# Tail of the MoE trunk: the last expert item's result is merged through indirect row DMAs instead of a one-hot matmul scatter

A Trainium2 kernel in raw Bass, reviewed for correctness before it was run.

## The reference

~~~python
import jax, jax.numpy as jnp
from jax import lax
import numpy as np
D_MODEL = 1024
BATCH = 1
SEQ = 256
DEPTH = 2
CONV_DIM = D_MODEL // 2
CONV_WIDTH = 31
POOL_WINDOWS = (2, 4, 8, 16)
N_POOL_GROUPS = len(POOL_WINDOWS)
POOL_DIM = D_MODEL // 2
POOL_GROUP_DIM = POOL_DIM // N_POOL_GROUPS
POOL_GROUP_OUT = D_MODEL // N_POOL_GROUPS
IN_SPLITS = (CONV_DIM, 2 * CONV_DIM, 2 * CONV_DIM + POOL_DIM, 2 * CONV_DIM + POOL_DIM + D_MODEL)
IN_COLS = 2 * CONV_DIM + POOL_DIM + 2 * D_MODEL
D_FF = 2816
N_EXPERTS = 8
TOP_K = 2
D_FF_EXPERT = 3584
RMS_EPS = 1e-6
LN_EPS = 1e-5
kernel_name = "hybrid_conv_pool_gated_moe_trunk"
def rms_norm(x, g):
    xf = x.astype(jnp.float32)
    y = xf * lax.rsqrt(jnp.mean(xf * xf, axis=-1, keepdims=True) + RMS_EPS)
    return (y * g.astype(jnp.float32)).astype(x.dtype)
def layer_norm(x, g, b):
    xf = x.astype(jnp.float32)
    mu = jnp.mean(xf, axis=-1, keepdims=True)
    xc = xf - mu
    var = jnp.mean(xc * xc, axis=-1, keepdims=True)
    y = xc * lax.rsqrt(var + LN_EPS) * g.astype(jnp.float32) + b.astype(jnp.float32)
    return y.astype(x.dtype)
def swiglu(h, w_gate, w_up, w_down):
    return (jax.nn.silu(h @ w_gate) * (h @ w_up)) @ w_down
def conformer_conv(a, b, dw, dw_b, ln_g, ln_b, w_conv_out):
    u = a * jax.nn.sigmoid(b)
    u = lax.conv_general_dilated(
        u, dw[:, None, :].astype(u.dtype), window_strides=(1,),
        padding=[(CONV_WIDTH - 1, 0)],
        dimension_numbers=("NWC", "WIO", "NWC"),
        feature_group_count=u.shape[-1]) + dw_b
    u = jax.nn.silu(layer_norm(u, ln_g, ln_b))
    return u @ w_conv_out
def multiscale_pool(p, w_pool, pool_scale):
    B, S, _ = p.shape
    pf = p.astype(jnp.float32).reshape(B, S, N_POOL_GROUPS, POOL_GROUP_DIM)
    cs = jnp.cumsum(pf, axis=1)
    pos = jnp.arange(S, dtype=jnp.int32)
    deltas = []
    for g, w in enumerate(POOL_WINDOWS):
        csg = cs[:, :, g]
        prev = jnp.pad(csg, ((0, 0), (w, 0), (0, 0)))[:, :S]
        count = jnp.minimum(pos + 1, w).astype(jnp.float32)[:, None]
        deltas.append((csg - prev) / count - pf[:, :, g])
    d = jnp.stack(deltas, axis=2).astype(p.dtype)
    y = jnp.einsum("bsgc,gco->bsgo", d, w_pool).reshape(B, S, D_MODEL)
    return y * pool_scale
def hybrid_mixer(h, w_in, conv_dw, conv_dw_b, conv_ln_g, conv_ln_b, w_conv_out,
                 w_pool, pool_scale, w_out):
    proj = h @ w_in
    a, b, p, gc, gp = jnp.split(proj, IN_SPLITS, axis=-1)
    yc = conformer_conv(a, b, conv_dw, conv_dw_b, conv_ln_g, conv_ln_b, w_conv_out)
    yp = multiscale_pool(p, w_pool, pool_scale)
    merged = jax.nn.sigmoid(gc) * yc + jax.nn.sigmoid(gp) * yp
    return merged @ w_out
def moe_ffn(h, router_w, w_gate, w_up, w_down):
    B, S, D = h.shape
    t = h.reshape(B * S, D)
    logits = (t @ router_w).astype(jnp.float32)
    top_v, top_i = lax.top_k(logits, TOP_K)
    top_p = jax.nn.softmax(top_v, axis=-1)
    comb = jnp.sum(jax.nn.one_hot(top_i, N_EXPERTS, dtype=jnp.float32) * top_p[..., None],
                   axis=1).astype(h.dtype)
    y = jnp.zeros_like(t)
    for e in range(N_EXPERTS):
        y = y + comb[:, e:e + 1] * swiglu(t, w_gate[e], w_up[e], w_down[e])
    return y.reshape(B, S, D)
def setup_inputs(seed: int = 0) -> dict:
    key = jax.random.key(seed)
    ks = iter(jax.random.split(key, 32))
    n_dense = (DEPTH + 1) // 2
    n_moe = DEPTH // 2
    f32 = jnp.float32
    def nrm(shape, scale):
        return jax.random.normal(next(ks), shape, f32) * scale
    def gain(shape):
        return 1.0 + 0.02 * jax.random.normal(next(ks), shape, f32)
    return {
        "x": nrm((BATCH, SEQ, D_MODEL), 1.0),
        "mix_norm": gain((DEPTH, D_MODEL)),
        "w_in": nrm((DEPTH, D_MODEL, IN_COLS), D_MODEL ** -0.5),
        "conv_dw": nrm((DEPTH, CONV_WIDTH, CONV_DIM), CONV_WIDTH ** -0.5),
        "conv_dw_b": nrm((DEPTH, CONV_DIM), 0.02),
        "conv_ln_g": gain((DEPTH, CONV_DIM)),
        "conv_ln_b": nrm((DEPTH, CONV_DIM), 0.02),
        "w_conv_out": nrm((DEPTH, CONV_DIM, D_MODEL), CONV_DIM ** -0.5),
        "w_pool": nrm((DEPTH, N_POOL_GROUPS, POOL_GROUP_DIM, POOL_GROUP_OUT), POOL_GROUP_DIM ** -0.5),
        "pool_scale": gain((DEPTH, D_MODEL)),
        "w_out": nrm((DEPTH, D_MODEL, D_MODEL), D_MODEL ** -0.5),
        "ffn_norm": gain((DEPTH, D_MODEL)),
        "dense_w_gate": nrm((n_dense, D_MODEL, D_FF), D_MODEL ** -0.5),
        "dense_w_up": nrm((n_dense, D_MODEL, D_FF), D_MODEL ** -0.5),
        "dense_w_down": nrm((n_dense, D_FF, D_MODEL), D_FF ** -0.5),
        "router_w": nrm((n_moe, D_MODEL, N_EXPERTS), D_MODEL ** -0.5),
        "moe_w_gate": nrm((n_moe, N_EXPERTS, D_MODEL, D_FF_EXPERT), D_MODEL ** -0.5),
        "moe_w_up": nrm((n_moe, N_EXPERTS, D_MODEL, D_FF_EXPERT), D_MODEL ** -0.5),
        "moe_w_down": nrm((n_moe, N_EXPERTS, D_FF_EXPERT, D_MODEL), D_FF_EXPERT ** -0.5),
        "final_norm": gain((D_MODEL,)),
    }
def reference(x, mix_norm, w_in, conv_dw, conv_dw_b, conv_ln_g, conv_ln_b, w_conv_out,
              w_pool, pool_scale, w_out, ffn_norm, dense_w_gate, dense_w_up, dense_w_down,
              router_w, moe_w_gate, moe_w_up, moe_w_down, final_norm):
    for layer in range(DEPTH):
        h = rms_norm(x, mix_norm[layer])
        x = x + hybrid_mixer(h, w_in[layer], conv_dw[layer], conv_dw_b[layer],
                             conv_ln_g[layer], conv_ln_b[layer], w_conv_out[layer],
                             w_pool[layer], pool_scale[layer], w_out[layer])
        h = rms_norm(x, ffn_norm[layer])
        i = layer // 2
        if layer % 2 == 0:
            x = x + swiglu(h, dense_w_gate[i], dense_w_up[i], dense_w_down[i])
        else:
            x = x + moe_ffn(h, router_w[i], moe_w_gate[i], moe_w_up[i], moe_w_down[i])
    return rms_norm(x, final_norm)
_drawn_inputs = setup_inputs
def setup_inputs(seed=0):
    import zlib
    import numpy as np
    out = dict(_drawn_inputs(seed))
    spreads = {}
    factors = {}
    for name, (base, spread) in spreads.items():
        noise = np.random.default_rng([zlib.crc32(name.encode()), seed]).standard_normal(out[name].shape)
        drawn = base * np.exp(spread * noise) if base else spread * noise
        out[name] = __import__('jax').numpy.asarray(drawn.astype(out[name].dtype))
    for name, factor in factors.items():
        out[name] = (out[name] * factor).astype(out[name].dtype)
    return out
~~~

## The kernel before

This version passed the check below.

Parts that the change does not touch are left out, as marked.

~~~python
from contextlib import ExitStack
import numpy as np
import concourse.bass as bass
from concourse import mybir
ALU = mybir.AluOpType
ACT = mybir.ActivationFunctionType
AX_X = mybir.AxisListType.X
F32 = mybir.dt.float32
F32R = mybir.dt.float32r
I32 = mybir.dt.int32
P = 128
UNIT = 2048
RAW = 7
RMS_EPS, LN_EPS = 1e-6, 1e-5
SPLIT = 3
OVER = 3
TABLE = 1 + 8 + OVER + 1
NOWHERE = -1000.0
class Seen:
    def __init__(self, per_item):
        self.per_item, self.n, self.item = per_item, {}, None
    def at(self, sem, n):
# ... lines 23 to 27 left out
def trunk_kernel(nc, x, mix_norm, w_in, conv_dw, conv_dw_b, conv_ln_g, conv_ln_b, w_conv_out, w_pool, pool_scale,
                 w_out, ffn_norm, dense_w_gate, dense_w_up, dense_w_down, router_w, moe_w_gate, moe_w_up,
                 moe_w_down, final_norm, out):
    _, S, D = x.shape
    L = w_in.shape[0]
    TAPS, CD = conv_dw.shape[1:]
    GROUPS, GD, GO = w_pool.shape[1:]
    FD = dense_w_gate.shape[2]
    E, _, FE = moe_w_gate.shape[1:]
    TB = S // P
    KD = D // P
    CC = CD // P
    N = 512
    PAD = TAPS - 1
    WINDOWS = (2, 4, 8, 16)
    REACH = max(WINDOWS)
    PRODS = 6
    SHARED = 15
    PRODUCTS = [(1, j) for j in range(TAPS)] + [(3, j) for j in range(SHARED)]
    DVE_TAPS = [(0, j) for j in range(TAPS)]
# ... lines 48 to 63 left out
    CONV_STEPS = len(DVE_TAPS) + 3
    FC = FE // N
    DC = FD // N
# ... lines 67 to 77 left out
    GATES = 3 * CD
# ... lines 79 to 97 left out
    MIXER = 2 * 7 + 1 + 2 + 4
    STREAM = mixer_units(0) + dense_units() + mixer_units(1)
    U0 = len(STREAM)
    UI = FC * 6
# ... lines 102 to 112 left out
    PER_ITEM = dict(hi_ready=UI, lo_ready=UI, unit_used=UI, silu_ready=FC, act_ready=FC,
# ... lines 114 to 116 left out
    PLACES = RAW + 3
    OFTEN = {p: turn for turn, first in ((0, 0), (4, 4)) for p in (first, first + 9, first + 17, first + 25, first + 34)}
# ... lines 119 to 123 left out
    FIRST, PIECES = 2, 4
# ... lines 125 to 141 left out
    FIRST_TURN = [0, 1, 2] * 2 + [0, 1, 2, 3] * 9
    TURN = [0, 1, 2, 3] * 4 + [0, 1, 2] * 2 + [0, 1, 2, 3] * 5
# ... lines 144 to 160 left out
    xn_rows = nc.dram_tensor("xn_rows", [S, D], F32).ap()
    sums = nc.dram_tensor("sums", [S + P, D], F32).ap()
    with ExitStack() as ctx:
        def sb(name, shape, dt=F32):
            return ctx.enter_context(nc.sbuf_tensor(name, shape, dt))
        def sem(name):
            return ctx.enter_context(nc.semaphore(name))
# ... lines 168 to 236 left out
        SLOT_ROW, MINUS_SLOT_ROW, NEXT_SHARE, SHARE = (small[:, i:i + 1] for i in range(8, 12))
# ... lines 238 to 256 left out
        bank = [ctx.enter_context(nc.psum_tensor(f"bank{i}", [P, N], F32)) for i in range(8)]
# ... lines 258 to 275 left out
        uT_done, uT_ready, conv_step = sem("uT_done"), sem("uT_ready"), sem("conv_step")
        prod_ready, prod_added = sem("prod_ready"), sem("prod_added")
        pooled_done, dT_hi_ready, dT_ready = sem("pooled_done"), sem("dT_hi_ready"), sem("dT_ready")
        mean_done, centred, centred_sq, var_done = sem("mean_done"), sem("centred"), sem("centred_sq"), sem("var_done")
        std_ready, normed, silu_conv = sem("std_ready"), sem("normed"), sem("silu_conv")
        cT_ready = sem("cT_ready")
        yp_merged, yc_gated, merged_ready = sem("yp_merged"), sem("yc_gated"), sem("merged_ready")
        silu_ready, act_ready = sem("silu_ready"), sem("act_ready")
        actT_landed, actT_hi, actT_ready = sem("actT_landed"), sem("actT_hi"), sem("actT_ready")
        y_hi_ready, y_ready = sem("y_hi_ready"), sem("y_ready")
        rw_hi_ready, rw_ready, xn_hi_ready = sem("rw_hi_ready"), sem("rw_ready"), sem("xn_hi_ready")
        gate_copied, gate_gathered = sem("gate_copied"), sem("gate_gathered")
        logits_done, diff_ready, probs_ready = sem("logits_done"), sem("diff_ready"), sem("probs_ready")
        logits_copied, logits_turned, pad_ready = sem("logits_copied"), sem("logits_turned"), sem("pad_ready")
        mask_ready, rank_done, total_done, tables_ready = sem("mask_ready"), sem("rank_done"), sem("total_done"), sem("tables_ready")
        xn_ready, xn_stored, x_stored = sem("xn_ready"), sem("xn_stored"), sem("x_stored")
        onehot_ready, index_done, index_ready = sem("onehot_ready"), sem("index_done"), sem("index_ready")
        found_ready, current_ready, y_scaled = sem("found_ready"), sem("current_ready"), sem("y_scaled")
        scattered, rows_landed, sums_landed = sem("scattered"), sem("rows_landed"), sem("sums_landed")
        tokT_landed, tokT_hi_ready, tokT_ready = sem("tokT_landed"), sem("tokT_hi_ready"), sem("tokT_ready")
        spreadT_landed, spreadT_ready = sem("spreadT_landed"), sem("spreadT_ready")
        scatter_done, scatter_added = sem("scatter_done"), sem("scatter_added")
        class MixerBanks:
            def __init__(self, low, high, x0, x1):
                self.low, self.high, self.x = low, high, x0 + x1
                self.u = x0
                self.mean, self.var = x0
                self.acc = self.pooled = x1
                self.yp = (x1, high)
                self.yc = (x0, low)
                self.merged = (high[0], x1[0], high[1], x1[1])
# ... lines 307 to 316 left out
        DENSE = DenseBanks(*MIX0.following())
        MIX1 = MixerBanks(*DENSE.following())
        R_LOW, R_HIGH, R_X0, R_X1 = MIX1.following()
        R_X = R_X0 + R_X1
        LOGITS_T, LOGITS, RANK, TOTAL = R_HIGH[0], R_HIGH[1], 3, R_HIGH[1]
        FIRST_TURNED = (6, 7, 2, 3)
# ... lines 323 to 329 left out
        V_MIX, V_FFN, V_CB, V_LG, V_LB = 0, 16, 32, 40, 48
        EARLY_ROWS, LATE_ROWS = 16, 40
        block = ctx.enter_context(nc.Block())
        @block.sync
        def _(sp):
            seen = Seen(PER_ITEM)
            def load(n, unit):
                blocks, width, source = unit[:3]
                slot, _, before = where(n, seen.item is not None)
                if before is not None:
                    sp.wait_ge(lo_ready, seen.at(lo_ready, pieces(before + 1)))
                elif slot >= RAW:
                    sp.wait_ge(unit_used, U0 - 2)
                dst = place[slot][:, 0:blocks * width].rearrange("p (k n) -> p k n", k=blocks)
                if isinstance(source, tuple):
                    half = width // 2
                    sp.dma_start(dst[:, :, 0:half], source[0]()).then_inc(raw_landed[slot], 16)
                    sp.dma_start(dst[:, :, half:], source[1]()).then_inc(raw_landed[slot], 16)
                elif len(unit) == 4:
                    dst = dst.rearrange("p k (s n) -> p k s n", s=unit[3])
                    for i in range(unit[3]):
                        sp.dma_start(dst[:, :, i, :], source()[:, :, i, :]).then_inc(raw_landed[slot], 16)
                else:
                    sp.dma_start(dst, source()).then_inc(raw_landed[slot], 16)
            def load_pieces(n, unit):
                dst = place[n][:, :].rearrange("p (k s n) -> p k s n", k=PIECES, s=unit[3])
                for k in range(PIECES):
                    sp.dma_start(dst[:, k, :, :], unit[2]()[:, k, :, :]).then_inc(piece_landed[PIECES * n + k], 16)
            def load_x(h):
                half = slice(h * N, (h + 1) * N)
                sp.dma_start(xs[:, :, half], x[0].rearrange("(b p) d -> p b d", p=P)[:, :, half]).then_inc(x_landed[h], 16)
            for n in range(FIRST):
                load_x(n)
# ... lines 363 to 371 left out
            seen.item = None
            sp.wait_ge(tables_ready, 1)
            n_items = sp.value_load(items[0:1, 0:1], min_val=E, max_val=E + OVER)
            with sp.If(n_items > E):
                with sp.Fori(E, n_items) as i:
                    seen.item = i
                    e = sp.value_load(items[0:1, bass.ds(i - (E - 1), 1)], min_val=0, max_val=E - 1)
                    for j, unit in enumerate(item_units(e)):
                        load(U0 + j, unit)
            sp.wait_ge(scattered, n_items * 16)
            for b in range(TB):
                sp.dma_start(xs[:, b, :], sums[b * P:(b + 1) * P, :]).then_inc(sums_landed, 16)
            for b in range(TB):
                sp.wait_ge(left_ready, b + 1)
                sp.dma_start(out[0, b * P:(b + 1) * P, 0:N], xs[:, b, 0:N]).then_inc(out_stored, 16)
            sp.wait_ge(out_stored, 16 * 2 * TB)
        def run_items(eng, seen, unit, item):
            base = dict(seen.n)
            item(0)
            for name, n in seen.n.items():
                assert n - base.get(name, 0) in (0, PER_ITEM.get(name, 0)), name
            def loop_body(i):
                seen.n = dict(base)
                seen.item, unit[0] = i, U0
                item(i)
            with eng.Fori(1, E) as i:
# ... lines 398 to 407 left out
        def _(pool):
# ... lines 409 to 420 left out
            step(pool.memset(mean_w[:, :], 1.0 / CD))
            pool.memset(small[:, 12:13], 0.0).then_inc(consts_ready, 1)
            def inverse_root():
                pool.wait_ge(meansq_ready, seen.next(meansq_ready))
                pool.tensor_tensor(small[:, 6:8], small[:, 2:4], small[:, 4:6], ALU.pow).then_inc(rstd_ready, 1)
            for g, w in enumerate(WINDOWS):
                pool.memset(band_0[:, g, w - 1:], 1.0 / w)
# ... lines 428 to 430 left out
                for band, cols in ((band_0, P + REACH), (band_1, P)):
# ... lines 432 to 435 left out
                    step(pool.tensor_tensor(band[:, g, 0:P], band[:, g, 0:P], ident[:, :], ALU.subtract))
            pool.memset(small[:, 12:13], 0.0).then_inc(consts_ready, 1)
            inverse_root()
            def router_constants():
# ... lines 440 to 457 left out
                step(pool.memset(comb_of[:, :], 0.0))
                pool.memset(small[:, 12:13], 0.0).then_inc(consts_ready, 1)
            for l in range(L):
                for c, first, n, before_this in ADDS:
# ... lines 462 to 469 left out
                for h in range(2):
                    for b in range(TB):
                        pool.wait_ge(gates_ready, seen.next(gates_ready))
                        part = gate_p[:, b, h * N:(h + 1) * N]
                        pool.tensor_tensor(part, part, row_gain[:, h * N:(h + 1) * N], ALU.mult).then_inc(gate_p_scaled, 1)
                if l == L - 1:
                    router_constants()
                for _ in range(2 if l == 0 else 1):
                    inverse_root()
            pool.wait_ge(rstd_ready, L + 2)
            for b in range(TB):
                pool.tensor_scalar(xn[b], xs[:, b, :], small[:, 6 + b:7 + b], None, ALU.mult).then_inc(xn_ready, 1)
            def gate_opened():
                pool.tensor_tensor(small[:, 15:16], small[:, 14:15], small[:, 14:15], ALU.add).then_inc(gate_passed, 1)
            def fetch_rows():
                pool.indirect_dma_start(tok_rows, None, xn_rows, bass.IndirectOffsetOnAxis(ap=next_rows[:, 1:2], axis=0),
                                        bounds_check=S - 1).then_inc(rows_landed, 16)
            def item(i):
                pool.wait_ge(gate_passed, seen.at(gate_passed, 1))
                pool.wait_ge(y_scaled, seen.next(y_scaled, 2))
                gate_opened()
                pool.indirect_dma_start(sums, bass.IndirectOffsetOnAxis(ap=current_row[:, 0:1], axis=0), y_rows, None,
                                        bounds_check=S + P - 1, compute_op=ALU.add).then_inc(scattered, 16)
                pool.wait_ge(gate_passed, seen.next(gate_passed, 2))
                pool.wait_ge(index_ready, seen.next(index_ready))
                gate_opened()
                fetch_rows()
            pool.wait_ge(xn_stored, 16 * TB)
            pool.wait_ge(x_stored, 16 * TB)
            gate_opened()
            seen.next(index_ready)
            run_items(pool, seen, [0], item)
            inverse_root()
        @block.scalar
        def _(act):
            seen = Seen(PER_ITEM)
            unit = [0]
            def split_to(n):
                while unit[0] < n:
                    u = unit[0]
                    slot, landed, _ = where(u, seen.item is not None)
                    act.wait_ge(raw_landed[slot], seen.at(raw_landed[slot], landed))
                    old = released_by(u, seen.item is not None)
                    if old is not None:
                        act.wait_ge(unit_used, seen.at(unit_used, old + 1))
                    elif u >= SPLIT:
                        act.wait_ge(unit_used, U0 + 2)
                    width = unit_width(u)
                    act.activation(w_hi[split_place(u, seen.item is not None)][:, 0:width], place[slot][:, 0:width], ACT.Copy).then_inc(hi_ready, 1)
                    unit[0] += 1
            def rstd(b):
                return small[:, 6 + b:7 + b]
            def sum_of_squares(b):
                act.activation(junk, xs[:, b, :], ACT.Square, accum_out=small[:, b:b + 1]).then_inc(sumsq_ready, 1)
                act.wait_ge(sumsq_ready, seen.next(sumsq_ready))
            def operand_block(k, dst, gain, block_of):
                scale = 1.0 if gain is None else vecs[:, gain + k:gain + k + 1]
                act.activation(dst(k), block_of(k), ACT.Copy, scale=scale).then_inc(hT_hi_ready, 1)
            def operand(h, dst, gain, banks):
                for k in range(4 * h, 4 * h + 4):
# ... lines 530 to 545 left out
            def gate_half(done, s, banks):
                dst, c = (gate_c, gate_p)[s // 2], (s % 2) * N
                act.wait_ge(unit_used, seen.at(unit_used, done))
                for b in range(TB):
                    act.activation(dst[:, b, c:c + N], bank[banks[b]][:, :], ACT.Sigmoid, scale=rstd(b)).then_inc(gates_ready, 1)
            def normed_input(U, gain, banks, before_gates=False):
                split_to(U + 2)
                operand(0, hT_of, gain, banks)
# ... lines 554 to 681 left out
            U = MIXER
# ... lines 683 to 719 left out
            def gathered_hi():
                for k in range(KD):
# ... lines 722 to 724 left out
                    act.activation(tokT_hi[:, k, :], bank[6 + k // 4][:, (k % 4) * P:(k % 4 + 1) * P], ACT.Copy,
                                   scale=vecs[:, g:g + 1]).then_inc(tokT_hi_ready, 1)
            def rows_of_item():
                act.wait_ge(unit_used, seen.at(unit_used, U0))
                act.wait_ge(current_ready, seen.next(current_ready))
                if seen.item is not None:
                    act.wait_ge(scattered, seen.at(scattered, 0))
                for h in range(2):
                    rows = xs[:, 0, h * N:(h + 1) * N] if seen.item is None else bank[4 + h][:, :]
                    act.activation(y_rows[:, h * N:(h + 1) * N], rows, ACT.Copy, scale=SHARE).then_inc(y_scaled, 1)
            def item_hidden_hi(slot=0):
                act.wait_ge(actT_landed, seen.next(actT_landed))
                act.activation(act_hi[:, slot, :, :], bank[2][:, :].rearrange("p (f t) -> p f t", f=4), ACT.Copy).then_inc(actT_hi, 1)
            act.wait_ge(unit_used, U0 + 2)
            for b in range(TB):
                act.activation(gate_rows[:, b * N:(b + 1) * N], bank[R_LOW[b]][:, :], ACT.Copy, scale=rstd(b)).then_inc(gate_copied, 1)
            first_hi()
            act.wait_ge(diff_ready, seen.next(diff_ready))
            act.activation(pair[:, 4, :], pair[:, 3, :], ACT.Sigmoid).then_inc(probs_ready, 1)
            act.activation(pair[:, 5, :], pair[:, 3, :], ACT.Sigmoid, scale=-1.0).then_inc(probs_ready, 1)
            act.activation(pair[:, 6, :], pair[:, 3, :], ACT.Silu)
            seen.next(tokT_landed, 2)
            act.wait_ge(xn_stored, 16 * TB)
            used_before = TB * (DC + 1)
            def item(i):
# ... lines 750 to 756 left out
                for c in range(FC):
# ... lines 758 to 764 left out
                    else:
                        act.wait_ge(unit_used, seen.at(unit_used, g + 2))
                    act.wait_ge(act_ready, seen.at(act_ready, used_before + c))
                    act.activation(tokA[:, 0, :], bank[0][:, :], ACT.Silu).then_inc(silu_ready, 1)
                    if first and c == 0:
                        rows_of_item()
                split_to(U0 + UI)
                item_hidden_hi(1)
            run_items(act, seen, unit, item)
            act.wait_ge(unit_used, seen.at(unit_used, U0))
            for h in range(2):
                act.activation(y_hi[:, h * N:(h + 1) * N], bank[4 + h][:, :], ACT.Copy).then_inc(y_hi_ready, 1)
            seen.item = None
            act.wait_ge(spreadT_landed, 1)
            act.activation(spreadT[:, :, :], bank[3][:, 0:TB * P].rearrange("p (b t) -> p b t", b=TB), ACT.Copy).then_inc(spreadT_ready, 1)
            for b in range(TB):
                for h in range(2):
                    act.wait_ge(scatter_added, 2 * b + h + 1)
                    act.activation((junk, tok_rows)[b][:, h * N:(h + 1) * N], xs[:, b, h * N:(h + 1) * N], ACT.Square,
                                   accum_out=small[:, 8 * h + b:8 * h + b + 1]).then_inc(sumsq_ready, 1)
            act.wait_ge(rstd_ready, seen.next(rstd_ready))
            act.wait_ge(gained, TB)
            for b in range(TB):
                act.activation(tokA[:, b, :], tokA[:, b, :], ACT.Copy, scale=rstd(b)).then_inc(right_ready, 1)
                act.wait_ge(right_ready, b + 1)
                act.dma_start(out[0, b * P:(b + 1) * P, N:], tokA[:, b, :]).then_inc(out_stored, 16)
        @block.vector
        def _(dve):
            seen = Seen(PER_ITEM)
            unit = [0]
            steps = [0]
            def step(ins):
                steps[0] += 1
                ins.then_inc(dve_step, 1)
                dve.wait_ge(dve_step, steps[0])
            def split_to(n):
                while unit[0] < n:
                    u = unit[0]
                    dve.wait_ge(hi_ready, seen.at(hi_ready, pieces(u + 1)))
                    width = unit_width(u)
                    slot, _, _ = where(u, seen.item is not None)
                    split = split_place(u, seen.item is not None)
                    dve.tensor_tensor(w_lo[split][:, 0:width], place[slot][:, 0:width],
                                      w_hi[split][:, 0:width].bitcast(F32), ALU.subtract).then_inc(lo_ready, 1)
                    unit[0] += 1
            def rstd(b):
                return small[:, 6 + b:7 + b]
            def mean_squares():
                dve.wait_ge(sumsq_ready, seen.next(sumsq_ready, TB))
                dve.tensor_scalar(small[:, 2:4], small[:, 0:2], 1.0 / D, RMS_EPS, ALU.mult, ALU.add).then_inc(meansq_ready, 1)
            def operand_block(k, hi, lo, gain, block_of):
                scale = 1.0 if gain is None else vecs[:, gain + k:gain + k + 1]
                dve.scalar_tensor_tensor(lo(k), block_of(k), scale, hi(k).bitcast(F32), ALU.mult, ALU.subtract).then_inc(hT_ready, 1)
            def operand(h, hi, lo, gain, banks):
                for k in range(4 * h, 4 * h + 4):
# ... lines 820 to 986 left out
            U = MIXER
# ... lines 988 to 1009 left out
            V = MIXER + 33
# ... lines 1011 to 1030 left out
            LG = r(T1)
# ... lines 1032 to 1079 left out
            N_OVER, HAS, SHIFT, INDEX = range(4)
# ... lines 1081 to 1105 left out
            for k in range(KD):
# ... lines 1107 to 1109 left out
                dve.scalar_tensor_tensor(tokT_lo[:, k, :], bank[FIRST_TURNED[k // 2]][:, (k % 2) * P:(k % 2 + 1) * P],
                                         vecs[:, g:g + 1], tokT_hi[:, k, :].bitcast(F32), ALU.mult,
                                         ALU.subtract).then_inc(tokT_ready, 1)
            dve.tensor_scalar(current_row[:, 0:1], SLOT_ROW, 0.0, None, ALU.add)
            dve.memset(SHARE, 0.0).then_inc(current_ready, 1)
            def combination_table():
                dve.wait_ge(probs_ready, 2)
                dve.tensor_tensor(r(T1), r(SEL1), per_e(pair[:, 4, :]), ALU.mult)
                step(dve.tensor_tensor(r(T2), r(SEL2), per_e(pair[:, 5, :]), ALU.mult))
                step(dve.tensor_tensor(combs, r(T1), r(T2), ALU.add))
                dve.tensor_reduce(over_columns(comb_of), overflow_sums(combs), AX_X, ALU.add).then_inc(tables_ready, 1)
            def gathered_lo():
                for k in range(KD):
                    if k % 4 == 0:
                        dve.wait_ge(tokT_hi_ready, seen.next(tokT_hi_ready, 4))
                    g = V_FFN + KD + k
                    dve.scalar_tensor_tensor(tokT_lo[:, k, :], bank[6 + k // 4][:, (k % 4) * P:(k % 4 + 1) * P],
                                             vecs[:, g:g + 1], tokT_hi[:, k, :].bitcast(F32), ALU.mult,
                                             ALU.subtract).then_inc(tokT_ready, 1)
            def rest_of_result():
                for h in range(2):
                    part = slice(h * N, (h + 1) * N)
                    dve.wait_ge(y_hi_ready, seen.next(y_hi_ready))
                    dve.tensor_tensor(y_lo[:, part], bank[4 + h][:, :], y_hi[:, part].bitcast(F32), ALU.subtract).then_inc(y_ready, 1)
            def add_scattered(b, column, banks):
                for h in range(2):
                    dve.wait_ge(scatter_done, seen.next(scatter_done))
                    part = xs[:, b, h * N:(h + 1) * N]
                    dve.scalar_tensor_tensor(part, bank[banks[h]][:, :], comb_of[:, bass.ds(column * TB + b, 1)], part,
                                             ALU.mult, ALU.add).then_inc(scatter_added, 1)
            def item_hidden_lo(slot=0):
                dve.wait_ge(actT_hi, seen.next(actT_hi))
                dve.tensor_tensor(act_lo[:, slot, :, :], bank[2][:, :].rearrange("p (f t) -> p f t", f=4),
                                  act_hi[:, slot, :, :].bitcast(F32), ALU.subtract).then_inc(actT_ready, 1)
            seen.next(index_done)
            def item(i):
                first = seen.item is None
                if not first:
                    split_to(U0 + 1)
                    gathered_lo()
                split_to(U0 + 3)
                for c in range(FC):
# ... lines 1152 to 1155 left out
                    if c == 2 + first:
                        dve.wait_ge(scattered, seen.next(scattered, 16))
                        dve.tensor_copy(SHARE, NEXT_SHARE)
                        dve.tensor_copy(current_row[:, 0:1], next_rows[:, 0:1]).then_inc(current_ready, 1)
                        gather_matrix(i + 2)
                        shares(i + 2).then_inc(onehot_ready, 1)
                    split_to(g + (7 if c else 6 if first else 5))
                    dve.wait_ge(silu_ready, seen.next(silu_ready))
                    dve.wait_ge(unit_used, seen.at(unit_used, g + 4))
                    dve.tensor_tensor(tokP[:, 0, :], bank[1][:, :], tokA[:, 0, :], ALU.mult).then_inc(act_ready, 1)
                    if first and c == 1:
                        combination_table()
                        dve.wait_ge(tables_ready, 1)
                        shares(1, step).then_inc(onehot_ready, 1)
                    if first and c == 2:
                        read_found(1, step)
                        next_share()
                        slot_rows(step)
                        dve.wait_ge(index_ready, 1)
                    if c == 3 + first:
                        read_found(seen.next(index_done))
                        next_share()
                        slot_rows()
                split_to(U0 + UI)
                item_hidden_lo(1)
            n_items = run_items(dve, seen, unit, item)
            gather_matrix(n_items).then_inc(onehot_ready, 1)
            rest_of_result()
            dve.wait_ge(sums_landed, 16 * TB)
            add_scattered(0, n_items, (6, 7))
            add_scattered(1, n_items, (0, 1))
            seen.item = None
            dve.wait_ge(gain_landed, 16 * (L + 1))
            dve.wait_ge(scatter_added, 2 * TB)
            for b in range(TB):
                dve.tensor_tensor(tokA[:, b, :], xs[:, b, N:], row_gain[:, N:], ALU.mult).then_inc(gained, 1)
            dve.wait_ge(sumsq_ready, seen.next(sumsq_ready, 2 * TB))
            step(dve.tensor_tensor(small[:, 2:4], small[:, 0:2], small[:, 8:10], ALU.add))
            dve.tensor_scalar(small[:, 2:4], small[:, 2:4], 1.0 / D, RMS_EPS, ALU.mult, ALU.add).then_inc(meansq_ready, 1)
            dve.wait_ge(rstd_ready, seen.next(rstd_ready))
            for b in range(TB):
                dve.scalar_tensor_tensor(xs[:, b, 0:N], xs[:, b, 0:N], rstd(b), row_gain[:, 0:N], ALU.mult,
                                         ALU.mult).then_inc(left_ready, 1)
        @block.tensor
        def _(pe):
            seen = Seen(PER_ITEM)
            def product(dst, a_hi, a_lo, b_hi, b_lo, start, stop):
                nc.tensor.matmul(dst, a_hi, b_hi, start=start, stop=False)
                nc.tensor.matmul(dst, a_hi, b_lo, start=False, stop=False)
                return nc.tensor.matmul(dst, a_lo, b_hi, start=False, stop=stop)
            def slab(U, a_hi, a_lo, banks, fresh=None, amid=None, between=None):
                for j in range(2):
                    if U:
                        pe.wait_ge(lo_ready, seen.at(lo_ready, pieces(U + j + 1)))
                    s = split_place(U + j, seen.item is not None)
                    for b, dst in enumerate(banks):
# ... lines 1212 to 1220 left out
                        if (j, b) == (0, 0) and amid is not None:
                            amid()
                    last.then_inc(unit_used, 1)
                    if j == 0 and between is not None:
                        between()
            def rows(U, units, a_hi, a_lo, dst, start, stop, between=None):
                for j in range(units):
                    pe.wait_ge(lo_ready, seen.at(lo_ready, pieces(U + j + 1)))
                    s = split_place(U + j, seen.item is not None)
                    for b in range(len(dst)):
                        for kk in range(2):
                            for h in range(2):
                                w = slice(kk * D + h * N, kk * D + (h + 1) * N)
                                last = product(bank[dst[b][h]][:, :], a_hi(2 * j + kk, b), a_lo(2 * j + kk, b),
                                               w_hi[s][:, w], w_lo[s][:, w], start and j == 0 and kk == 0,
                                               stop and j == units - 1 and kk == 1)
                    last.then_inc(unit_used, 1)
                    if j == 0 and between is not None:
                        between()
            def column_rows(U, k0, a_hi, a_lo, dst, start, stop, fresh=None, amid=None, after=6):
                pe.wait_ge(lo_ready, seen.at(lo_ready, pieces(U + 1)))
                s = split_place(U, seen.item is not None)
                steps = [(b, kk) for b in range(TB) for kk in range(4)]
                for n, (b, kk) in enumerate(steps):
# ... lines 1245 to 1249 left out
                    last = product(bank[dst[b]][:, :], a_hi(k0 + kk, b), a_lo(k0 + kk, b), w_hi[s][:, w], w_lo[s][:, w],
                                   start and kk == 0, stop and kk == 3)
                last.then_inc(unit_used, 1)
            def transpose_half(source, banks, h):
                for k in range(4 * h, 4 * h + 4):
# ... lines 1255 to 1348 left out
            IDENT_STEPS = 2
# ... lines 1350 to 1365 left out
            U = MIXER
# ... lines 1367 to 1401 left out
            MASK = 4
# ... lines 1403 to 1422 left out
            def gate_of_all_tokens():
                for j in range(2):
                    pe.wait_ge(lo_ready, pieces(U0 + j + 1))
                    s = split_place(U0 + j)
                    for b, dst in enumerate(low):
                        for kk in range(4):
# ... lines 1429 to 1434 left out
                            if (j, b, kk) == (0, 1, 3):
                                last.then_inc(unit_used, 1)
                            if (j, b) == (0, 1):
                                logits(k)
# ... lines 1439 to 1446 left out
                    if j == 0:
# ... lines 1448 to 1450 left out
                        done.then_inc(logits_done, 1)
                last.then_inc(unit_used, 1)
            def gather_turned():
                pe.wait_ge(onehot_ready, seen.next(onehot_ready))
                for k in range(KD):
                    for b in range(TB):
# ... lines 1457 to 1468 left out
            def find_rows(ready):
                pe.wait_ge(onehot_ready, ready)
                for b in range(TB):
                    last = nc.tensor.matmul(bank[3][:, 0:4], onehot[:, b, :], token[:, b, :], start=b == 0, stop=b == TB - 1)
                last.then_inc(index_done, 1)
            def gathered_transposes():
                pe.wait_ge(rows_landed, seen.next(rows_landed, 16))
                for h in range(2):
                    for k in range(4):
                        last = nc.tensor.transpose(bank[6 + h][:, k * P:(k + 1) * P], tok_rows[:, (4 * h + k) * P:(4 * h + k + 1) * P],
                                                   ident[:, :])
                    last.then_inc(tokT_landed, 1)
            def spread_transposes():
                for b in range(TB):
                    last = nc.tensor.transpose(bank[3][:, b * P:(b + 1) * P], onehot[:, b, :].bitcast(F32), ident[:, :])
                last.then_inc(spreadT_landed, 1)
            def scatter(b, banks):
                for h in range(2):
                    if b == 0:
                        pe.wait_ge(y_ready, seen.next(y_ready))
                    part = slice(h * N, (h + 1) * N)
                    nc.tensor.matmul(bank[banks[h]][:, :], spreadT[:, b, :], y_hi[:, part], start=True, stop=False)
                    nc.tensor.matmul(bank[banks[h]][:, :], spreadT[:, b, :], y_lo[:, part], start=False,
                                     stop=True).then_inc(scatter_done, 1)
            gate_of_all_tokens()
            gather_turned()
            pe.wait_ge(gate_copied, TB)
            first_index = seen.next(onehot_ready)
            dense_silu = TB * (DC + 1)
            def item(i):
                first = seen.item is None
                for c in range(FC):
                    g = U0 + max(0, 6 * c - 2)
                    if c:
                        pe.wait_ge(silu_ready, seen.at(silu_ready, dense_silu + c))
                    if first and c == 0:
                        slab(g + 2, tokT_hi, tokT_lo, low[1:], fresh=tokT_ready, between=gather_gate)
# ... lines 1506 to 1513 left out
                    if c == 5:
                        gathered_transposes()
                    if c:
                        pe.wait_ge(actT_ready, seen.next(actT_ready))
                        rows(g + 4, 2, hidden(act_hi), hidden(act_lo), [(4, 5)], c == 1, False,
                             between=(lambda: hidden_transposes(1, 4, (2,))) if c == FC - 1 else None)
                pe.wait_ge(actT_ready, seen.next(actT_ready))
                rows(U0 + UI - 2, 2, lambda f, b: act_hi[:, 1, f, :], lambda f, b: act_lo[:, 1, f, :], [(4, 5)], False, True)
            run_items(pe, seen, [0], item)
            pe.wait_ge(onehot_ready, seen.next(onehot_ready))
            spread_transposes()
            pe.wait_ge(spreadT_ready, 1)
            scatter(0, (6, 7))
            scatter(1, (0, 1))
_INS = ["x", "mix_norm", "w_in", "conv_dw", "conv_dw_b", "conv_ln_g", "conv_ln_b", "w_conv_out", "w_pool", "pool_scale",
        "w_out", "ffn_norm", "dense_w_gate", "dense_w_up", "dense_w_down", "router_w", "moe_w_gate", "moe_w_up",
        "moe_w_down", "final_norm"]
_OUTS = [((1, 256, 1024), "float32")]
def kernel(**inputs):
    import numpy as _np
    import concourse.bacc as _bacc
    from concourse import mybir as _mybir
    from concourse.bass_utils import run_bass_kernel_spmd as _run
    nc = _bacc.Bacc("TRN2", target_bir_lowering=False, num_devices=1)
    arrays, args = {}, []
    for name in _INS:
        a = _np.ascontiguousarray(inputs[name])
        arrays[f"in_{name}_dram"] = a
        args.append(nc.dram_tensor(f"in_{name}_dram", a.shape, _mybir.dt.from_np(a.dtype), kind="ExternalInput").ap())
    for i, (shape, dtype) in enumerate(_OUTS):
        dt = _mybir.dt.from_np(_np.dtype(dtype))
        args.append(nc.dram_tensor(f"out_{i}_dram", shape, dt, kind="ExternalOutput").ap())
# ... lines 1546 to 1549 left out
~~~

## The change

The last expert item's rows used to be spread back over all tokens with one-hot transposes and split-precision matmuls, and only then was the final norm taken. The new tail normalises and stores every row from `sums` while the last item is still finishing. It also gathers the base rows of that item's tokens into `y_rows`, adds the scaled PSUM result, normalises those rows alone and writes them over the stored output with an indirect scatter. This removes the PE work, the hi/lo split and most of the serial chain after the last matmul.

~~~diff
--- before.py
+++ after.py
@@ -281,9 +281,8 @@
         cT_ready = sem("cT_ready")
         yp_merged, yc_gated, merged_ready = sem("yp_merged"), sem("yc_gated"), sem("merged_ready")
         silu_ready, act_ready = sem("silu_ready"), sem("act_ready")
         actT_landed, actT_hi, actT_ready = sem("actT_landed"), sem("actT_hi"), sem("actT_ready")
-        y_hi_ready, y_ready = sem("y_hi_ready"), sem("y_ready")
         rw_hi_ready, rw_ready, xn_hi_ready = sem("rw_hi_ready"), sem("rw_ready"), sem("xn_hi_ready")
         gate_copied, gate_gathered = sem("gate_copied"), sem("gate_gathered")
         logits_done, diff_ready, probs_ready = sem("logits_done"), sem("diff_ready"), sem("probs_ready")
         logits_copied, logits_turned, pad_ready = sem("logits_copied"), sem("logits_turned"), sem("pad_ready")
@@ -292,10 +291,10 @@
         onehot_ready, index_done, index_ready = sem("onehot_ready"), sem("index_done"), sem("index_ready")
         found_ready, current_ready, y_scaled = sem("found_ready"), sem("current_ready"), sem("y_scaled")
         scattered, rows_landed, sums_landed = sem("scattered"), sem("rows_landed"), sem("sums_landed")
         tokT_landed, tokT_hi_ready, tokT_ready = sem("tokT_landed"), sem("tokT_hi_ready"), sem("tokT_ready")
-        spreadT_landed, spreadT_ready = sem("spreadT_landed"), sem("spreadT_ready")
-        scatter_done, scatter_added = sem("scatter_done"), sem("scatter_added")
+        last_base_landed, last_added, last_gained = sem("last_base_landed"), sem("last_added"), sem("last_gained")
+        last_ready, last_stored = sem("last_ready"), sem("last_stored")
         class MixerBanks:
             def __init__(self, low, high, x0, x1):
                 self.low, self.high, self.x = low, high, x0 + x1
                 self.u = x0
@@ -384,8 +383,9 @@
             for b in range(TB):
                 sp.wait_ge(left_ready, b + 1)
                 sp.dma_start(out[0, b * P:(b + 1) * P, 0:N], xs[:, b, 0:N]).then_inc(out_stored, 16)
             sp.wait_ge(out_stored, 16 * 2 * TB)
+            sp.wait_ge(last_stored, 16)
         def run_items(eng, seen, unit, item):
             base = dict(seen.n)
             item(0)
             for name, n in seen.n.items():
@@ -497,10 +497,22 @@
             pool.wait_ge(xn_stored, 16 * TB)
             pool.wait_ge(x_stored, 16 * TB)
             gate_opened()
             seen.next(index_ready)
-            run_items(pool, seen, [0], item)
+            n_items = run_items(pool, seen, [0], item)
+            pool.wait_ge(scattered, n_items * 16)
+            pool.wait_ge(current_ready, seen.at(current_ready, 1))
+            pool.indirect_dma_start(y_rows, None, sums, bass.IndirectOffsetOnAxis(ap=current_row[:, 0:1], axis=0),
+                                    bounds_check=S - 1, oob_is_err=False).then_inc(last_base_landed, 16)
+            seen.item = None
             inverse_root()
+            pool.wait_ge(left_ready, TB)
+            pool.wait_ge(right_ready, TB)
+            inverse_root()
+            pool.wait_ge(out_stored, 16 * 2 * TB)
+            pool.wait_ge(last_ready, 2)
+            pool.indirect_dma_start(out[0], bass.IndirectOffsetOnAxis(ap=current_row[:, 0:1], axis=0), y_rows, None,
+                                    bounds_check=S - 1, oob_is_err=False).then_inc(last_stored, 16)
         @block.scalar
         def _(act):
             seen = Seen(PER_ITEM)
             unit = [0]
@@ -770,25 +782,25 @@
                         rows_of_item()
                 split_to(U0 + UI)
                 item_hidden_hi(1)
             run_items(act, seen, unit, item)
-            act.wait_ge(unit_used, seen.at(unit_used, U0))
-            for h in range(2):
-                act.activation(y_hi[:, h * N:(h + 1) * N], bank[4 + h][:, :], ACT.Copy).then_inc(y_hi_ready, 1)
             seen.item = None
-            act.wait_ge(spreadT_landed, 1)
-            act.activation(spreadT[:, :, :], bank[3][:, 0:TB * P].rearrange("p (b t) -> p b t", b=TB), ACT.Copy).then_inc(spreadT_ready, 1)
+            act.wait_ge(sums_landed, 16 * TB)
             for b in range(TB):
-                for h in range(2):
-                    act.wait_ge(scatter_added, 2 * b + h + 1)
-                    act.activation((junk, tok_rows)[b][:, h * N:(h + 1) * N], xs[:, b, h * N:(h + 1) * N], ACT.Square,
-                                   accum_out=small[:, 8 * h + b:8 * h + b + 1]).then_inc(sumsq_ready, 1)
+                act.activation(y_hi[:, :], xs[:, b, :], ACT.Square, accum_out=small[:, b:b + 1]).then_inc(sumsq_ready, 1)
             act.wait_ge(rstd_ready, seen.next(rstd_ready))
             act.wait_ge(gained, TB)
             for b in range(TB):
                 act.activation(tokA[:, b, :], tokA[:, b, :], ACT.Copy, scale=rstd(b)).then_inc(right_ready, 1)
                 act.wait_ge(right_ready, b + 1)
                 act.dma_start(out[0, b * P:(b + 1) * P, N:], tokA[:, b, :]).then_inc(out_stored, 16)
+            for h in range(2):
+                act.wait_ge(last_added, h + 1)
+                act.activation(y_hi[:, h * N:(h + 1) * N], y_rows[:, h * N:(h + 1) * N], ACT.Square,
+                               accum_out=small[:, 8 + h:9 + h]).then_inc(sumsq_ready, 1)
+            act.wait_ge(last_gained, 1)
+            act.wait_ge(rstd_ready, seen.next(rstd_ready))
+            act.activation(y_rows[:, N:], tokP[:, 0, :], ACT.Copy, scale=rstd(0)).then_inc(last_ready, 1)
         @block.vector
         def _(dve):
             seen = Seen(PER_ITEM)
             unit = [0]
@@ -1125,19 +1137,8 @@
                     g = V_FFN + KD + k
                     dve.scalar_tensor_tensor(tokT_lo[:, k, :], bank[6 + k // 4][:, (k % 4) * P:(k % 4 + 1) * P],
                                              vecs[:, g:g + 1], tokT_hi[:, k, :].bitcast(F32), ALU.mult,
                                              ALU.subtract).then_inc(tokT_ready, 1)
-            def rest_of_result():
-                for h in range(2):
-                    part = slice(h * N, (h + 1) * N)
-                    dve.wait_ge(y_hi_ready, seen.next(y_hi_ready))
-                    dve.tensor_tensor(y_lo[:, part], bank[4 + h][:, :], y_hi[:, part].bitcast(F32), ALU.subtract).then_inc(y_ready, 1)
-            def add_scattered(b, column, banks):
-                for h in range(2):
-                    dve.wait_ge(scatter_done, seen.next(scatter_done))
-                    part = xs[:, b, h * N:(h + 1) * N]
-                    dve.scalar_tensor_tensor(part, bank[banks[h]][:, :], comb_of[:, bass.ds(column * TB + b, 1)], part,
-                                             ALU.mult, ALU.add).then_inc(scatter_added, 1)
             def item_hidden_lo(slot=0):
                 dve.wait_ge(actT_hi, seen.next(actT_hi))
                 dve.tensor_tensor(act_lo[:, slot, :, :], bank[2][:, :].rearrange("p (f t) -> p f t", f=4),
                                   act_hi[:, slot, :, :].bitcast(F32), ALU.subtract).then_inc(actT_ready, 1)
@@ -1178,25 +1179,33 @@
                         slot_rows()
                 split_to(U0 + UI)
                 item_hidden_lo(1)
             n_items = run_items(dve, seen, unit, item)
-            gather_matrix(n_items).then_inc(onehot_ready, 1)
-            rest_of_result()
-            dve.wait_ge(sums_landed, 16 * TB)
-            add_scattered(0, n_items, (6, 7))
-            add_scattered(1, n_items, (0, 1))
+            last_used = seen.at(unit_used, U0)
             seen.item = None
             dve.wait_ge(gain_landed, 16 * (L + 1))
-            dve.wait_ge(scatter_added, 2 * TB)
+            dve.wait_ge(sums_landed, 16 * TB)
             for b in range(TB):
                 dve.tensor_tensor(tokA[:, b, :], xs[:, b, N:], row_gain[:, N:], ALU.mult).then_inc(gained, 1)
-            dve.wait_ge(sumsq_ready, seen.next(sumsq_ready, 2 * TB))
-            step(dve.tensor_tensor(small[:, 2:4], small[:, 0:2], small[:, 8:10], ALU.add))
-            dve.tensor_scalar(small[:, 2:4], small[:, 2:4], 1.0 / D, RMS_EPS, ALU.mult, ALU.add).then_inc(meansq_ready, 1)
+            mean_squares()
             dve.wait_ge(rstd_ready, seen.next(rstd_ready))
             for b in range(TB):
                 dve.scalar_tensor_tensor(xs[:, b, 0:N], xs[:, b, 0:N], rstd(b), row_gain[:, 0:N], ALU.mult,
                                          ALU.mult).then_inc(left_ready, 1)
+            dve.wait_ge(unit_used, last_used)
+            dve.wait_ge(last_base_landed, 16)
+            for h in range(2):
+                part = y_rows[:, h * N:(h + 1) * N]
+                dve.scalar_tensor_tensor(part, bank[4 + h][:, :], SHARE, part, ALU.mult, ALU.add).then_inc(last_added, 1)
+            dve.wait_ge(last_added, 2)
+            dve.tensor_tensor(tokP[:, 0, :], y_rows[:, N:], row_gain[:, N:], ALU.mult).then_inc(last_gained, 1)
+            dve.wait_ge(sumsq_ready, seen.next(sumsq_ready))
+            step(dve.tensor_scalar(small[:, 10:11], small[:, 8:9], 1.0 / D, RMS_EPS, ALU.mult, ALU.add))
+            dve.wait_ge(sumsq_ready, seen.next(sumsq_ready))
+            dve.tensor_scalar(small[:, 2:3], small[:, 9:10], 1.0 / D, small[:, 10:11], ALU.mult, ALU.add).then_inc(meansq_ready, 1)
+            dve.wait_ge(rstd_ready, seen.next(rstd_ready))
+            dve.scalar_tensor_tensor(y_rows[:, 0:N], y_rows[:, 0:N], rstd(0), row_gain[:, 0:N], ALU.mult,
+                                     ALU.mult).then_inc(last_ready, 1)
         @block.tensor
         def _(pe):
             seen = Seen(PER_ITEM)
             def product(dst, a_hi, a_lo, b_hi, b_lo, start, stop):
@@ -1477,20 +1486,8 @@
                     for k in range(4):
                         last = nc.tensor.transpose(bank[6 + h][:, k * P:(k + 1) * P], tok_rows[:, (4 * h + k) * P:(4 * h + k + 1) * P],
                                                    ident[:, :])
                     last.then_inc(tokT_landed, 1)
-            def spread_transposes():
-                for b in range(TB):
-                    last = nc.tensor.transpose(bank[3][:, b * P:(b + 1) * P], onehot[:, b, :].bitcast(F32), ident[:, :])
-                last.then_inc(spreadT_landed, 1)
-            def scatter(b, banks):
-                for h in range(2):
-                    if b == 0:
-                        pe.wait_ge(y_ready, seen.next(y_ready))
-                    part = slice(h * N, (h + 1) * N)
-                    nc.tensor.matmul(bank[banks[h]][:, :], spreadT[:, b, :], y_hi[:, part], start=True, stop=False)
-                    nc.tensor.matmul(bank[banks[h]][:, :], spreadT[:, b, :], y_lo[:, part], start=False,
-                                     stop=True).then_inc(scatter_done, 1)
             gate_of_all_tokens()
             gather_turned()
             pe.wait_ge(gate_copied, TB)
             first_index = seen.next(onehot_ready)
@@ -1519,13 +1516,8 @@
                              between=(lambda: hidden_transposes(1, 4, (2,))) if c == FC - 1 else None)
                 pe.wait_ge(actT_ready, seen.next(actT_ready))
                 rows(U0 + UI - 2, 2, lambda f, b: act_hi[:, 1, f, :], lambda f, b: act_lo[:, 1, f, :], [(4, 5)], False, True)
             run_items(pe, seen, [0], item)
-            pe.wait_ge(onehot_ready, seen.next(onehot_ready))
-            spread_transposes()
-            pe.wait_ge(spreadT_ready, 1)
-            scatter(0, (6, 7))
-            scatter(1, (0, 1))
 _INS = ["x", "mix_norm", "w_in", "conv_dw", "conv_dw_b", "conv_ln_g", "conv_ln_b", "w_conv_out", "w_pool", "pool_scale",
         "w_out", "ffn_norm", "dense_w_gate", "dense_w_up", "dense_w_down", "router_w", "moe_w_gate", "moe_w_up",
         "moe_w_down", "final_norm"]
 _OUTS = [((1, 256, 1024), "float32")]
~~~

## The check

The check is the build for the chip, then a run in the instruction-level simulator with its race detector on. The run must end, and the outputs must be finite and agree with the reference within bounds. The ways it can end:

A. it passes
B. a data race: two accesses to the same memory (SBUF, PSUM or DRAM) that nothing orders, a PSUM bank conflict among them
C. a semaphore race: a wait that different increments can meet, or an increment or clear that is not ordered with a wait and can change what the wait sees
D. deadlock or hang: instructions wait on each other for ever, whether the build finds the cycle, the simulator stops, or the run times out
E. NaN or inf turns up in an output or on the way
F. wrong values: finite, but they differ from the reference by more than the check allows
G. a read of memory that was never written or still holds another tile's data, or an access out of bounds
H. the build refuses the kernel: no space, an operand or instruction that the hardware rules do not allow, or a check of the builder such as low-precision accumulation
I. the chip stops the program with an error

## The review, before the run

**Row gather.** Pool waits `scattered` at `n_items * 16` before it reads `sums` and overwrites `y_rows`. That covers every scatter-add and the last DMA read of `y_rows`. `current_ready` gets one increment before the items and one per item. `seen.at(current_ready, 1)` after `run_items` is therefore 1 + n_items, the final `current_row`. SP also reads `sums`, but two reads do not conflict.

**Padding slots.** Indices above S-1 are skipped with `oob_is_err=False`, so those partitions keep the earlier scaled rows. ACT wrote those on all partitions, so they are finite. The final scatter skips the same slots.

**SHARE and bank 4/5.** `SHARE` is `small` column 11. The new tail writes columns 0–3 and 6–10, so it survives. DVE waits `unit_used` at U0 + n_items·UI before reading `bank[4 + h]`, and nothing writes those banks later.

**Small columns.** Columns 8 and 9 (`SLOT_ROW`, `MINUS_SLOT_ROW`) become square sums only after `last_added`, behind DVE's last use. Column 10 is stepped before it is used as a scalar. Column 2 is rewritten after the first `rstd_ready`, so Pool has read it.

**Counts.** With L = TB = 2, `sumsq_ready` goes from 8 to 10 for the full rows, then 11 and 12 for the halves. `meansq_ready` and `rstd_ready` go 5, then 6. Pool waits `left_ready` and `right_ready` at TB before the second `inverse_root`, so `rstd(b)` is not overwritten under its readers. `last_ready` takes one increment from ACT and one from DVE, and Pool waits for 2.

**Output.** Pool waits `out_stored` at `16 * 2 * TB` before its scatter, so the overlapping DRAM writes are ordered. SP waits `last_stored`. The waits form no cycle.

**y_rows in the tail.** ACT's write to the right half follows `last_gained` and the second `rstd_ready`. DVE's write to the left half follows both square sums. Both are ordered.

**tokA and tokP.** DVE is the last reader of `tokA[:, 0, :]`, and its wait on `actT_hi` shows that read is done. `tokP` is rewritten after `unit_used` reaches its end.

**Square scratch, least trusted.** The new loop is `act.activation(y_hi[:, :], xs[:, b, :], ACT.Square, accum_out=small[:, b:b + 1])` for b = 0 and 1. Both trips write the whole of `y_hi`, with no wait between them. The increments of `sumsq_ready` are awaited by DVE, not by ACT before its second write.

Outside PE, the rest of the kernel never does this. `sum_of_squares` writes `junk` and then executes `act.wait_ge(sumsq_ready, seen.next(sumsq_ready))`, a stall whose only visible use is to order the next write of `junk`. The old tail gave its four squares four disjoint regions through `(junk, tok_rows)[b][:, h * N:(h + 1) * N]`. Pool waits `gate_passed` before each rewrite of its one-column dummy.

Those habits suggest that the race detector does not take same-engine program order as ordering two overlapping writes. If so, b = 1 races with b = 0 on all 1024 columns. The later half-row squares into `y_hi` are safe, because the `rstd_ready` wait lies between.

`y_hi` is also written earlier than before. The old code waited for all of `unit_used`; the new code waits only for `sums_landed`, while PE may still run its last units. If `y_hi` is a view of a buffer those units read, that is a second race. Its allocation is not shown.

**Numerics and build.** Adding `bank * SHARE` to an fp32 base is at least as accurate as the split matmul. The mixed immediate and pointer scalars look legal.

Chances: A 0.30, B 0.57, C 0.02, D 0.02, E 0.01, F 0.03, G 0.02, H 0.03, I 0.00.

Forecast: B

## The result

The version failed with a data race.

~~~text
RaceCondition: Single-core race (core 0)
WRITE(y_hi) without proper synchronization with prior op WRITE(y_hi) which is Activation instruction #861, but this WRITE is only synchronized with Activation instructions through #858.
Prior Instruction I-2993 : ACT Activation wait:S[sums_landed]>=32 out=[dt.float32r@y_hi_set:[[1024, 128], [1, 1024]], dt.float32@small_set:[[16, 128], [1, 1]]] in=[dt.float32@xs_set:[[2048, 128], [1, 1024]], 0, 1, 0] func=ActivationFunctionType.Square  update:S[sumsq_ready]++1
Current Instruction I-2994 : ACT Activation out=[dt.float32r@y_hi_set:[[1024, 128], [1, 1024]], dt.float32@small_set+1:[[16, 128], [1, 1]]] in=[dt.float32@xs_set+1024:[[2048, 128], [1, 1024]], 0, 1, 0] func=ActivationFunctionType.Square  update:S[sumsq_ready]++1
~~~

## The repair

A later version passed the same check. Against the failing version:

~~~diff
--- before.py
+++ after.py
@@ -492,22 +492,26 @@
                                         bounds_check=S + P - 1, compute_op=ALU.add).then_inc(scattered, 16)
                 pool.wait_ge(gate_passed, seen.next(gate_passed, 2))
                 pool.wait_ge(index_ready, seen.next(index_ready))
                 gate_opened()
                 fetch_rows()
             pool.wait_ge(xn_stored, 16 * TB)
             pool.wait_ge(x_stored, 16 * TB)
             gate_opened()
             seen.next(index_ready)
-            n_items = run_items(pool, seen, [0], item)
-            pool.wait_ge(scattered, n_items * 16)
+            run_items(pool, seen, [0], item)
+            pool.wait_ge(gate_passed, seen.at(gate_passed, 1))
             pool.wait_ge(current_ready, seen.at(current_ready, 1))
-            pool.indirect_dma_start(y_rows, None, sums, bass.IndirectOffsetOnAxis(ap=current_row[:, 0:1], axis=0),
+            gate_opened()
+            pool.wait_ge(gate_passed, seen.at(gate_passed, 2))
+            pool.wait_ge(scattered, seen.at(scattered, 0))
+            gate_opened()
+            pool.indirect_dma_start(y_rows, None, sums[0:S, :], bass.IndirectOffsetOnAxis(ap=current_row[:, 0:1], axis=0),
                                     bounds_check=S - 1, oob_is_err=False).then_inc(last_base_landed, 16)
             seen.item = None
             inverse_root()
             pool.wait_ge(left_ready, TB)
             pool.wait_ge(right_ready, TB)
             inverse_root()
             pool.wait_ge(out_stored, 16 * 2 * TB)
             pool.wait_ge(last_ready, 2)
             pool.indirect_dma_start(out[0], bass.IndirectOffsetOnAxis(ap=current_row[:, 0:1], axis=0), y_rows, None,
@@ -780,19 +784,19 @@
                     act.activation(tokA[:, 0, :], bank[0][:, :], ACT.Silu).then_inc(silu_ready, 1)
                     if first and c == 0:
                         rows_of_item()
                 split_to(U0 + UI)
                 item_hidden_hi(1)
             run_items(act, seen, unit, item)
             seen.item = None
             act.wait_ge(sums_landed, 16 * TB)
             for b in range(TB):
-                act.activation(y_hi[:, :], xs[:, b, :], ACT.Square, accum_out=small[:, b:b + 1]).then_inc(sumsq_ready, 1)
+                act.activation((y_hi, y_lo)[b][:, :], xs[:, b, :], ACT.Square, accum_out=small[:, b:b + 1]).then_inc(sumsq_ready, 1)
             act.wait_ge(rstd_ready, seen.next(rstd_ready))
             act.wait_ge(gained, TB)
             for b in range(TB):
                 act.activation(tokA[:, b, :], tokA[:, b, :], ACT.Copy, scale=rstd(b)).then_inc(right_ready, 1)
                 act.wait_ge(right_ready, b + 1)
                 act.dma_start(out[0, b * P:(b + 1) * P, N:], tokA[:, b, :]).then_inc(out_stored, 16)
             for h in range(2):
                 act.wait_ge(last_added, h + 1)
                 act.activation(y_hi[:, h * N:(h + 1) * N], y_rows[:, h * N:(h + 1) * N], ACT.Square,
~~~

## Which parts matter

Each of these was run through the same check:

- only the part of the repair at lines 501 to 504 (from `n_items = run_items(pool, seen, [0], item)`) of the failing version: failed with a data race, as before
- only the part of the repair at lines 789 to 789 (from `act.activation(y_hi[:, :], xs[:, b, :], ACT.Square, accum_out=small[:,`) of the failing version: passed the check

## Why

The fault is in the new ACT tail: `act.activation(y_hi[:, :], xs[:, b, :], ACT.Square, accum_out=small[:, b:b + 1]).then_inc(sumsq_ready, 1)`, run for b = 0 and b = 1. The sums go to different columns of `small`. The elementwise squares of both trips go to the same 128 by 1024 elements of `y_hi`.

The two instructions in the message are these two trips. The prior one carries `wait:S[sums_landed]>=32`, which is 16 * TB with TB = 2, and writes `small_set`. The current one reads `xs_set+1024` and writes `small_set+1`, which is b = 1. It carries no wait at all.

The first trip raises `sumsq_ready` on completion. DVE waits for that count in `mean_squares()`. ACT does not wait for it. ACT's next wait is `act.wait_ge(rstd_ready, seen.next(rstd_ready))`, after the loop.

When b = 1 issues, the waits ACT has met prove only that its instructions through #858 are complete. The first square is #861. The checker does not count program order on ACT as completion of the earlier write here, so it reports write against write. Which instructions #859 and #860 are cannot be read from the printed code.

The code removed by the change kept clear of this. Its four squares went to four disjoint regions through `(junk, tok_rows)[b][:, h * N:(h + 1) * N]`. The surviving `sum_of_squares` reuses `junk`, but waits for its own `sumsq_ready` after each square.

The line of the repair that matters is `act.activation((y_hi, y_lo)[b][:, :], xs[:, b, :], ACT.Square, ...)`. The two trips now write different buffers, so there is no overlap left to order. The change had removed the visible use of `y_lo` as the low half of the result, which left it free as scratch. The later half-row squares into `y_hi` come after ACT's wait on `rstd_ready`. That count depends on `meansq_ready`, which follows DVE's wait for both full-row squares.

The runs of parts decide the rest. That line alone passed. The Pool part alone (the `gate_passed` and `gate_opened` steps, `seen.at(scattered, 0)`, and `sums[0:S, :]`) still failed with a data race. It is therefore neither a cure nor needed for this check.

The cure is real in that the overlapping write is gone; nothing was hidden from the checker. What it removes looks harmless to the values, though. In the printed code nothing reads the squares in `y_hi`; only the sums in `small` are used.

A wait on `sumsq_ready` between the two trips, as `sum_of_squares` does, should also order them (not run). The evidence does not say whether the Pool lines serve speed or something else.

## On a chip

Probably only the checker objects: both writes put scratch squares into `y_hi`, and no printed line reads them, so the order in which they land cannot change the output. This rests on the code. The Trainium skill's page on PSUM also calls ScalarE's queue strict FIFO, but no chip run is shown.

## The review in hindsight

The review was right, and named the failing line as the place deserving least trust. The deciding step was: "Both trips write the whole of `y_hi`, with no wait between them." It then asked who awaits `sumsq_ready`, found DVE and not ACT, and compared this with `sum_of_squares` and the old four-region scratch. From those habits it inferred that same-engine order does not satisfy the checker, and the message confirms this for two ACT writes to SBUF.

Its other doubt, that `y_hi` might be "a view of a buffer those units read", proved empty. The message shows a `y_hi_set` with rows of 1024 elements. The run with only the scratch line repaired still writes `y_hi` after `sums_landed` alone, and it passed. The allocation is left out above, so leaving that point open was fair.

## What to carry to other kernels

When a change redirects throwaway outputs, such as the elementwise result beside an `accum_out`, trace those writes as carefully as the useful ones. Two ScalarE instructions that write the same SBUF bytes need a completed wait or an explicit drain between them, or disjoint scratch, for this race detector; the accumulating matmuls in `product`, which write one PSUM bank with no wait between them, are not such a case. A semaphore increment that only another engine awaits does not by itself order the engine's own next write; look for a later wait on something that depends on a signal the other engine gives after it, as `rstd_ready` depends on DVE's `meansq_ready` here. When a loop over blocks replaces finer pieces, check that each trip still has its own scratch.
